# First expert gather reworked: gathered as token rows, kept in SBUF and transposed into the expert operand

A Trainium2 kernel in raw Bass, reviewed for correctness before it was run.

## The reference

~~~python
import math
import jax, jax.numpy as jnp
from jax import lax
import numpy as np
D_MODEL = 1024
BATCH = 1
SEQ = 256
DEPTH = 1
DEC_BATCH = 8
DEC_SEQ = 8
PAST_LEN = 2048
PAGE_SIZE = 128
GLA_HEADS = 4
GLA_DK = D_MODEL // 8
GLA_DV = D_MODEL // 4
GLA_KEY = GLA_HEADS * GLA_DK
GLA_VAL = GLA_HEADS * GLA_DV
GATE_RANK = 16
GATE_NORMALIZER = 16.0
GLA_CHUNK = 64
RMS_EPS = 1e-6
POOL_GROUPS = 4
POOL_WIDTH = D_MODEL // 2
POOL_GC = POOL_WIDTH // POOL_GROUPS
POOL_WINDOWS = (2, 4, 8, 16)
POOL_WMAX = 16
POOL_BUF = POOL_WMAX - 1
N_EXPERTS = 32
TOP_K = 4
D_FF = D_MODEL
SWIGLU_LIMIT = 7.0
GLU_ALPHA = 1.702
MOE_BLOCK = 128
LN_EPS = 1e-5
DEEPNORM_ALPHA = (2.0 * DEPTH) ** 0.25
DEEPNORM_BETA = (8.0 * DEPTH) ** -0.25
IN_SIZES = (GLA_KEY, GLA_KEY, GLA_VAL, GATE_RANK, GLA_VAL, POOL_WIDTH, D_MODEL, D_MODEL)
N_IN = sum(IN_SIZES)
kernel_name = 'gla_pool_gated_moe_deepnorm_step'
def _split_in(h):
    parts = []
    off = 0
    for n in IN_SIZES:
        parts.append(h[..., off:off + n])
        off += n
    return parts
def _layer_norm(x, g, b):
    xf = x.astype(jnp.float32)
    mu = jnp.mean(xf, -1, keepdims=True)
    var = jnp.mean(jnp.square(xf - mu), -1, keepdims=True)
    y = (xf - mu) * lax.rsqrt(var + LN_EPS) * g.astype(jnp.float32) + b.astype(jnp.float32)
    return y.astype(x.dtype)
def _gla_chunked(q, k, v, glog, s0):
    B, L = q.shape[:2]
    C = math.gcd(L, GLA_CHUNK)
    n = L // C
    def to_chunks(t):
        return jnp.moveaxis(t.reshape(B, n, C, *t.shape[2:]), 1, 0)
    mask = jnp.tril(jnp.ones((C, C), dtype=bool))[None, None]
    def step(s, inp):
        qc, kc, vc, gc = inp
        b = jnp.cumsum(gc, axis=1)
        b_ref = b[:, C // 2:C // 2 + 1]
        a = jnp.einsum('bihd,bjhd->bhij', qc * jnp.exp(b - b_ref), kc * jnp.exp(b_ref - b))
        a = jnp.where(mask, a, 0.0)
        o = (jnp.einsum('bhij,bjhv->bihv', a, vc)
             + jnp.einsum('bihd,bhdv->bihv', qc * jnp.exp(b), s))
        b_last = b[:, -1]
        s = (jnp.exp(b_last)[..., None] * s
             + jnp.einsum('bjhd,bjhv->bhdv', kc * jnp.exp(b_last[:, None] - b), vc))
        return s, o
    s, o = lax.scan(step, s0, (to_chunks(q), to_chunks(k), to_chunks(v), to_chunks(glog)))
    o = jnp.moveaxis(o, 0, 1).reshape(B, L, GLA_HEADS, GLA_DV)
    return o, s
def _pool_mix(u, buf, w_grp, scale):
    L = u.shape[1]
    ext = jnp.concatenate([buf.astype(jnp.float32), u.astype(jnp.float32)], axis=1)
    N = ext.shape[1]
    W = POOL_WMAX
    cs = jnp.cumsum(jnp.pad(ext, ((0, 0), (W, 0), (0, 0))), axis=1)
    cs = jnp.pad(cs, ((0, 0), (1, 0), (0, 0)))
    e = jnp.arange(N - L, N)
    outs = []
    for gi, w in enumerate(POOL_WINDOWS):
        sl = slice(gi * POOL_GC, (gi + 1) * POOL_GC)
        win_sum = cs[:, W + 1 + N - L:W + 1 + N, sl] - cs[:, W + 1 - w + N - L:W + 1 - w + N, sl]
        cnt = jnp.minimum(w, e + 1).astype(jnp.float32)[None, :, None]
        outs.append(win_sum / cnt - ext[:, N - L:, sl])
    pooled = jnp.concatenate(outs, axis=-1)
    B = pooled.shape[0]
    pooled = jnp.einsum('blgc,gcd->blgd', pooled.reshape(B, L, POOL_GROUPS, POOL_GC),
                        w_grp.astype(jnp.float32)).reshape(B, L, POOL_WIDTH)
    pooled = pooled * scale.astype(jnp.float32)
    return pooled, ext[:, N - POOL_BUF:]
def _mixer(x, s0, buf0, w_in, w_gk2, b_gk, gla_norm_w, w_branch_gla, w_pool_grp, pool_scale,
           w_branch_pool, b_gates, w_out):
    B, L, _ = x.shape
    f32 = jnp.float32
    h = x @ w_in
    q, k, v, lr, g, u, ga, gb = _split_in(h)
    q = q.astype(f32).reshape(B, L, GLA_HEADS, GLA_DK) * (GLA_DK ** -0.5)
    k = k.astype(f32).reshape(B, L, GLA_HEADS, GLA_DK)
    v = v.astype(f32).reshape(B, L, GLA_HEADS, GLA_DV)
    glog = jax.nn.log_sigmoid((lr @ w_gk2 + b_gk).astype(f32)) / GATE_NORMALIZER
    glog = glog.reshape(B, L, GLA_HEADS, GLA_DK)
    o, s_new = _gla_chunked(q, k, v, glog, s0.astype(f32))
    o = o * lax.rsqrt(jnp.mean(jnp.square(o), -1, keepdims=True) + RMS_EPS) * gla_norm_w.astype(f32)
    o = o * jax.nn.silu(g.astype(f32).reshape(B, L, GLA_HEADS, GLA_DV))
    branch_a = o.reshape(B, L, GLA_VAL).astype(x.dtype) @ w_branch_gla
    pooled, buf_new = _pool_mix(u, buf0, w_pool_grp, pool_scale)
    branch_b = pooled.astype(x.dtype) @ w_branch_pool
    gate_a = jax.nn.sigmoid(ga + b_gates[:D_MODEL])
    gate_b = jax.nn.sigmoid(gb + b_gates[D_MODEL:])
    merged = gate_a * branch_a + gate_b * branch_b
    return merged @ w_out, s_new, buf_new
def _moe(x2, w_router, b_router, w_gu, b_gu, w_down, b_down):
    M, D = x2.shape
    MK = M * TOP_K
    logits = (x2 @ w_router).astype(jnp.float32) + b_router.astype(jnp.float32)
    top_v, top_i = lax.top_k(logits, TOP_K)
    gate_w = jax.nn.softmax(top_v, axis=-1)
    flat_e = top_i.reshape(-1)
    flat_tok = jnp.arange(MK, dtype=jnp.int32) // TOP_K
    order = jnp.argsort(flat_e)
    se = flat_e[order]
    stok = flat_tok[order]
    sw = gate_w.reshape(-1)[order]
    counts = jnp.bincount(flat_e, length=N_EXPERTS)
    padded = (counts + MOE_BLOCK - 1) // MOE_BLOCK * MOE_BLOCK
    pad_end = jnp.cumsum(padded)
    pad_start = pad_end - padded
    start = jnp.cumsum(counts) - counts
    dest = pad_start[se] + jnp.arange(MK, dtype=jnp.int32) - start[se]
    n_blocks = -(-(MK + N_EXPERTS * (MOE_BLOCK - 1)) // MOE_BLOCK)
    n_rows = n_blocks * MOE_BLOCK
    row_tok = jnp.full((n_rows,), M, dtype=jnp.int32).at[dest].set(stok)
    x_pad = jnp.concatenate([x2, jnp.zeros((1, D), x2.dtype)], axis=0)
    xb = x_pad[row_tok].reshape(n_blocks, MOE_BLOCK, D)
    block_e = jnp.minimum(jnp.searchsorted(pad_end, jnp.arange(n_blocks) * MOE_BLOCK, side='right'),
                          N_EXPERTS - 1)
    def expert_block(args):
        xblk, e = args
        hh = xblk @ w_gu[e] + b_gu[e]
        gate = jnp.minimum(hh[:, :D_FF], SWIGLU_LIMIT)
        up = jnp.clip(hh[:, D_FF:], -SWIGLU_LIMIT, SWIGLU_LIMIT)
        act = (up + 1.0) * (gate * jax.nn.sigmoid(GLU_ALPHA * gate))
        return act @ w_down[e] + b_down[e]
    res = lax.map(expert_block, (xb, block_e)).reshape(n_rows, D)
    y = jnp.zeros((M, D), jnp.float32).at[stok].add(sw[:, None] * res[dest].astype(jnp.float32))
    return y.astype(x2.dtype)
def _layer(x, s0, buf0, mix_w, ln1_g, ln1_b, moe_w, ln2_g, ln2_b):
    B, L, D = x.shape
    mix, s_new, buf_new = _mixer(x, s0, buf0, *mix_w)
    h = _layer_norm(DEEPNORM_ALPHA * x + mix, ln1_g, ln1_b)
    f = _moe(h.reshape(B * L, D), *moe_w).reshape(B, L, D)
    y = _layer_norm(DEEPNORM_ALPHA * h + f, ln2_g, ln2_b)
    return y, s_new, buf_new
def setup_inputs(seed: int = 0) -> dict:
    key = jax.random.key(seed)
    ks = jax.random.split(key, 32)
    nrm = jax.random.normal
    f32 = jnp.float32
    col_scale = jnp.concatenate([jnp.full((n,), DEEPNORM_BETA if i == 2 else 1.0, f32)
                                 for i, n in enumerate(IN_SIZES)])
    return {
        'x_prompt': nrm(ks[0], (BATCH, SEQ, D_MODEL), f32),
        'x_sample': nrm(ks[1], (DEC_BATCH, DEC_SEQ, D_MODEL), f32),
        'state_gla': 0.3 * nrm(ks[2], (DEPTH, DEC_BATCH, GLA_HEADS, GLA_DK, GLA_DV), f32),
        'state_pool': nrm(ks[3], (DEPTH, DEC_BATCH, POOL_BUF, POOL_WIDTH), f32),
        'w_in': nrm(ks[4], (DEPTH, D_MODEL, N_IN), f32) * D_MODEL ** -0.5 * col_scale,
        'w_gk2': nrm(ks[5], (DEPTH, GATE_RANK, GLA_KEY), f32) * GATE_RANK ** -0.5,
        'b_gk': 0.1 * nrm(ks[6], (DEPTH, GLA_KEY), f32),
        'gla_norm_w': 1.0 + 0.02 * nrm(ks[7], (DEPTH, GLA_DV), f32),
        'w_branch_gla': nrm(ks[8], (DEPTH, GLA_VAL, D_MODEL), f32) * GLA_VAL ** -0.5,
        'w_pool_grp': nrm(ks[9], (DEPTH, POOL_GROUPS, POOL_GC, POOL_GC), f32) * POOL_GC ** -0.5,
        'pool_scale': 1.0 + 0.1 * nrm(ks[10], (DEPTH, POOL_WIDTH), f32),
        'w_branch_pool': nrm(ks[11], (DEPTH, POOL_WIDTH, D_MODEL), f32) * POOL_WIDTH ** -0.5,
        'b_gates': 0.1 * nrm(ks[12], (DEPTH, 2 * D_MODEL), f32),
        'w_out': nrm(ks[13], (DEPTH, D_MODEL, D_MODEL), f32) * D_MODEL ** -0.5 * DEEPNORM_BETA,
        'ln1_g': 1.0 + 0.02 * nrm(ks[14], (DEPTH, D_MODEL), f32),
        'ln1_b': 0.02 * nrm(ks[15], (DEPTH, D_MODEL), f32),
        'w_router': nrm(ks[16], (DEPTH, D_MODEL, N_EXPERTS), f32) * D_MODEL ** -0.5,
        'b_router': 0.01 * nrm(ks[17], (DEPTH, N_EXPERTS), f32),
        'w_gu': nrm(ks[18], (DEPTH, N_EXPERTS, D_MODEL, 2 * D_FF), f32) * D_MODEL ** -0.5,
        'b_gu': 0.02 * nrm(ks[19], (DEPTH, N_EXPERTS, 2 * D_FF), f32),
        'w_down': nrm(ks[20], (DEPTH, N_EXPERTS, D_FF, D_MODEL), f32) * D_FF ** -0.5 * DEEPNORM_BETA,
        'b_down': 0.02 * nrm(ks[21], (DEPTH, N_EXPERTS, D_MODEL), f32),
        'ln2_g': 1.0 + 0.02 * nrm(ks[22], (DEPTH, D_MODEL), f32),
        'ln2_b': 0.02 * nrm(ks[23], (DEPTH, D_MODEL), f32),
    }
def reference(x_prompt, x_sample, state_gla, state_pool, w_in, w_gk2, b_gk, gla_norm_w, w_branch_gla,
              w_pool_grp, pool_scale, w_branch_pool, b_gates, w_out, ln1_g, ln1_b, w_router, b_router,
              w_gu, b_gu, w_down, b_down, ln2_g, ln2_b):
    yp = x_prompt
    ys = x_sample
    Bp = x_prompt.shape[0]
    gla_p, pool_p, gla_s, pool_s = [], [], [], []
    for l in range(DEPTH):
        mix_w = (w_in[l], w_gk2[l], b_gk[l], gla_norm_w[l], w_branch_gla[l], w_pool_grp[l],
                 pool_scale[l], w_branch_pool[l], b_gates[l], w_out[l])
        moe_w = (w_router[l], b_router[l], w_gu[l], b_gu[l], w_down[l], b_down[l])
        s0_p = jnp.zeros((Bp, GLA_HEADS, GLA_DK, GLA_DV), jnp.float32)
        buf0_p = jnp.zeros((Bp, 0, POOL_WIDTH), jnp.float32)
        yp, sp, bp = _layer(yp, s0_p, buf0_p, mix_w, ln1_g[l], ln1_b[l], moe_w, ln2_g[l], ln2_b[l])
        ys, ss, bs = _layer(ys, state_gla[l], state_pool[l], mix_w, ln1_g[l], ln1_b[l], moe_w,
                            ln2_g[l], ln2_b[l])
        gla_p.append(sp.astype(state_gla.dtype))
        pool_p.append(bp.astype(state_pool.dtype))
        gla_s.append(ss.astype(state_gla.dtype))
        pool_s.append(bs.astype(state_pool.dtype))
    new_gla_prompt = jnp.stack(gla_p, 0)
    new_pool_prompt = jnp.stack(pool_p, 0)
    new_gla_sample = jnp.stack(gla_s, 0)
    new_pool_sample = jnp.stack(pool_s, 0)
    return (yp, ys, new_gla_prompt, new_pool_prompt, new_gla_sample, new_pool_sample)
_drawn_inputs = setup_inputs
def setup_inputs(seed=0):
    import zlib
    import numpy as np
    out = dict(_drawn_inputs(seed))
    spreads = {}
    factors = {'gla_norm_w': 4.362,
     'b_router': 3.849,
     'b_gu': 8.0,
     'b_down': 6.459,
     'ln2_g': 2.827,
     'ln2_b': 2.909}
    for name, (base, spread) in spreads.items():
        noise = np.random.default_rng([zlib.crc32(name.encode()), seed]).standard_normal(out[name].shape)
        drawn = base * np.exp(spread * noise) if base else spread * noise
        out[name] = __import__('jax').numpy.asarray(drawn.astype(out[name].dtype))
    for name, factor in factors.items():
        out[name] = (out[name] * factor).astype(out[name].dtype)
    return out
~~~

## The kernel before

This version passed the check below.

Parts that the change does not touch are left out, as marked.

~~~python
from contextlib import ExitStack
import concourse.bass as bass
from concourse import mybir
D = 1024
KC = D // 128
NP, B, L = 256, 8, 8
NS = B * L
NT = NP + NS
HEADS, DK, DV = 4, 128, 256
C = 64
PBUF = 15
NE, TOPK = 32, 4
CAP = 64
PASSES = NT // CAP
RANKS = 24
ALPHA = 2.0 ** 0.25
LIMIT, GLU_ALPHA = 7.0, 1.702
RMS_EPS, LN_EPS = 1e-6, 1e-5
TILES = [(0, 128), (128, 128), (256, 64)]
ORDER = (2, 0, 1)
RING = 8
HIGH = 8
XLOW = 10
MORE = 4
MORE_AT = 12
SLOTS = (MORE_AT + MORE) // 2
UNIT = 2048
WIDE = 2 * UNIT
MIX_UNITS = ([("k", i) for i in range(2)] + [("q", i) for i in range(2)] + [("v", i) for i in range(4)]
# ... lines 30 to 33 left out
NSPLIT = len(MIX_UNITS) - 4
UNIT_NO = {u: n for n, u in enumerate(MIX_UNITS)}
NMIX = len(MIX_UNITS)
UP_UNITS, DOWN_UNITS = KC // 2, KC // 4
EXP_UNITS = UP_UNITS + DOWN_UNITS
COL0 = {"q": 0, "k": 512, "v": 1024, "lr": 2048, "g": 2064, "u": 3088, "ga": 3600, "gb": 4624}
PRODUCTS = ([("k", i) for i in range(4)] + [("lr",)] + [("q", 0)]
# ... lines 41 to 53 left out
NO = {p: n for n, p in enumerate(PRODUCTS)}
LAST_USE = [len(range(i, len(PRODUCTS), 8)) for i in range(8)]
# ... lines 56 to 63 left out
UNIT_SEQ = {unit_at(n): n for n in range(NE * EXP_UNITS)}
PERIOD = 4
CST = {}
NCST = 0
# ... lines 68 to 96 left out
NID = NE * (PASSES - 1)
XT = 0
QR = 2560
KR = 3840
QE = 5120
KE = 6400
WLR = 7680
BB = 7680
EE = 8960
GA2 = 9216
VR = 10240
KLT = 13312
OT = 14848
WRT = GA2 + 640
OH1 = WRT + 256
FOLD = BB + 1088
SP = 17408
SS = 19456
G = 21504
SO = 24064
RMS = SO + 2048
CONST = 26624
BGU = CONST + NCST
COLS = BGU + 512
BR = COLS + 42
PACKED = BR + NE - CONST
DEC = BR + NE
MISC = DEC + 48
ARENA = MISC + 48
LONE = 8
Y = 0
RK = 3072
GW = 3552
MSK = 3648
LG = 3744
RES = 3840
OH = 4864
IDR = 5632
XGT = 5816
G1 = 7864
SLOT_T = 8376
WS = 8696
LOW1 = 8704
SG = 9728
HIGH_H = VR
LOW2 = KLT
MX = 14336
RT = 14344
ACTT = 14848
LISTS = ACTT
U1 = 15360
BDR = 15872
GWT = 16896
GWR = 17216
LOW0 = 17408
MORE_SLOTS = 18432
LN2 = MORE_SLOTS
def build(nc, x_p, x_s, state_gla, state_pool, w_gk2, w_grp,
# ... lines 155 to 159 left out
    ALU = mybir.AluOpType
    ACT = mybir.ActivationFunctionType
    ds = bass.ds
    with ExitStack() as ctx:
        def sem(name):
            return ctx.enter_context(nc.semaphore(name))
        f32r = mybir.dt.float32r
        with nc.sbuf_tensor("under_x", [128, G], f32), nc.sbuf_tensor("x_alone", [128, KC * NT], f32) as x_alone:
            pass
        with nc.sbuf_tensor("arena_r", [128, ARENA], f32r) as ar_r, \
                nc.sbuf_tensor("ring_r", [128, MORE_AT, UNIT], f32r) as ring_r:
            pass
        ar = ctx.enter_context(nc.sbuf_tensor("arena", [128, ARENA], f32))
        ring = ctx.enter_context(nc.sbuf_tensor("ring", [128, MORE_AT, UNIT], f32))
        with nc.sbuf_tensor("alone_r", [128, WIDE], f32r) as alone_r:
            pass
        alone = ctx.enter_context(nc.sbuf_tensor("alone", [128, WIDE], f32))
        top_idx = ctx.enter_context(nc.sbuf_tensor("top_idx", [128, 8], u32))
        later = ctx.enter_context(nc.sbuf_tensor("later", [1, 2, RANKS], i32))
        n_later = ctx.enter_context(nc.sbuf_tensor("n_later", [1, 8], i32))
        ps = [ctx.enter_context(nc.psum_tensor(f"bank{i}", [128, 512], f32)) for i in range(8)]
# ... lines 181 to 233 left out
        wr_rows = reg(FOLD + 320, 2 * NE, 2)
        oh1 = reg(OH1, 128)
        pool_out_p = ar[0:PBUF, SP + 1024:SP + 1536]
        pool_out_s = ar[0:NS, SS:SS + 512]
# ... lines 238 to 240 left out
        LATER_AT = SLOTS - EXP_UNITS
        wlr = reg(KE, KC * 16, KC)
        wgk2 = ar[0:16, KE + 128:KE + 640]
        lrt = ar[0:16, KE + 640:KE + 960]
        x_raw = x_alone[:, :].rearrange("p (c t) -> p c t", c=KC)
        bdn_rows = ar[0:3 * NE, BDR:BDR + D]
        bdn_parts = ar_r[0:3 * NE, RES:RES + D]
        gw3 = reg(SLOT_T, 9 * NE, 3, 3)
        gwt = ar_r[0:3 * NE, GWT:GWT + NT]
        bgu = reg(BGU, 512, 16)
        cols = reg(COLS, 42)
        dec = reg(DEC, 48, HEADS)
        brt = reg(BR, NE)
        y = reg(Y, 3 * D, 3)
        hrow = y
        h_parts = ([ar_r[:, HIGH_H + t * D:HIGH_H + (t + 1) * D] for t in range(3)],
                   [ar_r[:, at:at + D] for at in (LOW0, LOW1, LOW2)])
        xgt = reg(XGT, 2048, KC)
        onehot = ar_r[:, OH:OH + 768].rearrange("p (a t s) -> p a t s", a=2, t=3)
        ident_r = ar_r[:, IDR:IDR + 128]
        actt = reg(ACTT, 512, KC)
        g1 = reg(G1, 512, KC)
        u1 = reg(U1, 512, KC)
        sg = reg(SG, 512, KC)
        hg = reg(G1, 512)
        hu = reg(U1, 512)
        res_parts = (ar_r[:, RES:RES + D], ar_r[:, BDR:BDR + D])
        slot_t = (ar_r[:, SLOT_T:SLOT_T + NT], ar_r[:, GWT:GWT + NT])
        slot_w = reg(WS, 2)
        rank = reg(RK, 3 * PASSES * NE, 3)
        gw = reg(GW, 3 * NE, 3)
        gw_parts = [reg_r(GWR + 96 * i, 3 * NE, 3) for i in range(2)]
        msk = reg(MSK, 3 * NE, 3)
        lg = reg(LG, 3 * NE, 3)
        mx = reg(MX, 8)
        oh = reg(RT, 3 * TOPK * NE, 3, TOPK)
        lists = ar[0:1, LISTS:LISTS + 2 * NID]
# ... lines 278 to 380 left out
        y_final_0 = sem("y_final_0")
        dve_step = sem("dve_step")
        act_step = sem("act_step")
        onehot_early = sem("onehot_early")
        onehot_ready = sem("onehot_ready")
        fold_ready = sem("fold_ready")
        fold_done = sem("fold_done")
        xb_ready = sem("xb_ready")
        oh1_ready = sem("oh1_ready")
        parts_step = sem("parts_step")
        parts_ready = sem("parts_ready")
        ident_ready = sem("ident_ready")
        rows_zero = sem("rows_zero")
        bdn_high = sem("bdn_high")
        bdn_ready = sem("bdn_ready")
        gw_step = sem("gw_step")
        res_high = sem("res_high")
        gathered = sem("gathered")
        xgt_ready = sem("xgt_ready")
        slots_turned = sem("slots_turned")
        slot_ready = sem("slot_ready")
        up_used = sem("up_used")
        down_used = sem("down_used")
        hg_ready = sem("hg_ready")
        hu_ready = sem("hu_ready")
        turned = sem("turned")
        gate_ready = sem("gate_ready")
        swish_ready = sem("swish_ready")
        act_ready = sem("act_ready")
        res_ready = sem("res_ready")
        pieces = sem("pieces")
        added = sem("added")
        blk = sem("blk_step")
        def full(name):
            n = NO[name]
            return bank_full[n % 8], n // 8 + 1
        def freed(name):
# ... lines 418 to 425 left out
        LAST = {}
# ... lines 427 to 435 left out
        AFTER = {}
# ... lines 437 to 445 left out
        def parts(n):
            if n == 0:
                raw, lo = [x.rearrange("p (h c n) -> p h c n", h=2, c=KC) for x in (ring[:, 0, :], ring_r[:, 0, :])]
                return [raw, ring_r[:, HIGH, :].rearrange("p (c n) -> p c n", c=KC), lo]
            chunks = 4 if MIX_UNITS[n][0] == "bb" else KC
            return [x.rearrange("p (c n) -> p c n", c=chunks)
                    for x in (ring[:, n % RING, :], ring_r[:, HIGH + n % 2, :], ring_r[:, n % RING, :])]
# ... lines 453 to 457 left out
        POSITIONS = [MORE_AT, MORE_AT + 2, XLOW, 0, 2, HIGH, 4, 6]
        FREE_AFTER = ([None] * (MORE // 2) + [("gb", 7)] + [LAST[MIX_UNITS[-7]], LAST[MIX_UNITS[-5]]] + [LAST[("bb", 1)]]
                      + [LAST[MIX_UNITS[-3]], LAST[MIX_UNITS[-1]]])
        MIX_FILLS = [len(range(s, NMIX, RING)) if s < RING else 0 for s in range(MORE_AT + MORE)]
# ... lines 462 to 485 left out
        ROWS = [slice(0, 128), slice(0, 128), slice(NS, 128)]
        block = ctx.enter_context(nc.Block())
        @block.sync
        def _(sp):
# ... lines 490 to 492 left out
            for n, (kind, i) in enumerate(MIX_UNITS):
# ... lines 494 to 504 left out
                if n == 2 * RING:
                    sp.wait_ge(*full(("v", 3, 2)))
                    is_up, e, j = unit_at(LONE)
                    sp.dma_start(slot_view(-1), (w_gu if is_up else w_down)[e, j, :, :]).then_inc(alone_in, 16)
            def load_unit(is_up, e, j, pos, halves=False):
                signal = alone_in if pos < 0 else filled[POSITIONS[pos]]
                dst = slot_view(pos)
# ... lines 512 to 615 left out
        def _(pe):
# ... lines 617 to 622 left out
            THREE = ((0, 0), (0, 1), (1, 0))
            def split(n, half):
                pe.wait_ge(split_ready, 2 * n + half + 1)
            def weights_times(kind, i, rhs, chunks=KC, per_unit=2, between=None):
                n = UNIT_NO[(kind, i // per_unit)]
                w = parts(n)[1:]
# ... lines 629 to 804 left out
            for i in range(8):
                weights_times("bb", i, pg, chunks=4, per_unit=4)
            def turn_h(t, h_count):
                n = TILES[t][1]
                for half in range(2):
                    pe.wait_ge(h_ready, h_count + half)
                    o = claim(("ht", t, half))
                    for c in range(4):
                        f0 = (4 * half + c) * 128
                        last = nc.tensor.transpose(o[:, c * n:(c + 1) * n], hrow[0:n, t, f0:f0 + 128], ident[0:n, 0:n])
                    last.then_inc(full(("ht", t, half))[0], 1)
            def router(t, ht_count):
# ... lines 817 to 822 left out
            def ranks(t, mask_count):
                o = claim(("rk", t))
                before = ORDER[:ORDER.index(t)]
                if before:
                    pe.wait_ge(mask_ready, mask_count - 1)
                for s in before:
                    n = TILES[s][1]
                    mm(o[:, 0:NE], cst("ones", p=n), msk[0:n, s, :], start=s == ORDER[0], stop=False)
                pe.wait_ge(mask_ready, mask_count)
                n = TILES[t][1]
                mm(o[:, 0:NE], cst("upto", p=n), msk[0:n, t, :], start=not before, stop=True)\
                    .then_inc(full(("rk", t))[0], 1)
            def turn_block(j):
                pe.wait_ge(freed(("out", j, 1)), NO[("out", j, 1)] // 8 + 1)
                o = claim(("xb", j))
                for c in range(2):
                    f0 = j * 256 + c * 128
                    last = nc.tensor.transpose(o[:, c * 128:(c + 1) * 128], xr[:, 1, f0:f0 + 128], ident)
                last.then_inc(full(("xb", j))[0], 1)
            def router_block(j):
                pe.wait_ge(xb_ready, j + 1)
                for c in range(2 * j, 2 * j + 2):
                    last = mm(bank(("lg", 1))[:, 0:NE], ot[:, c, 128:256], wr_gain[:, c, :], start=c == 0, stop=c == KC - 1)
                return last
            def released(i):
                n = (i + EX0) % 8
                pe.wait_ge(bank_free[n], LAST_USE[n])
            def first_gather(tiles, chunks):
                for c in chunks:
                    for t in tiles:
                        for a in range(2):
                            mm(ex[6 + c // 4][:, (c % 4) * 128:(c % 4 + 1) * 128], h_parts[a][t][:, c * 128:(c + 1) * 128],
                               onehot[:, 0, t, :], start=t == tiles[0] and a == 0 and c % 4 == 0,
                               stop=False, skip_group_check=True)
            def last_gather(half):
                for c in range(4 * half, 4 * half + 4):
                    last = mm(ex[6 + half][:, (c % 4) * 128:(c % 4 + 1) * 128], hrow[:, 1, c * 128:(c + 1) * 128], oh1,
                              start=False, stop=True, skip_group_check=True)
                last.then_inc(gathered, 1)
            for j in range(4):
                pe.wait_ge(*unit_landed("out", j))
            samples_times("out", 0, ga, counted=merged)
            samples_times("out", 1, ga)
            for j in range(4):
                tokens_times("out", j, 0, ga)
            pe.wait_ge(fold_ready, 1)
            o = claim(("fold",))
            mm(o[:, 0:2 * NE], cst("ones"), wr_sums.rearrange("p a e -> p (a e)"), start=True, stop=True)\
                .then_inc(full(("fold",))[0], 1)
            turn_h(2, 1)
            router(2, 2)
            tokens_times("out", 0, 1, ga)
            turn_h(0, 3)
            tokens_times("out", 1, 1, ga)
            ranks(2, 2)
            router(0, 4)
            turn_block(0)
            tokens_times("out", 2, 1, ga)
            ranks(0, 3)
            turn_block(1)
            claim(("lg", 1))
            router_block(0)
            turn_block(2)
            tokens_times("out", 3, 1, ga)
            router_block(1)
            turn_block(3)
            router_block(2)
            router_block(3).then_inc(full(("lg", 1))[0], 1)
            released(6)
            pe.wait_ge(rows_zero, 1)
            pe.wait_ge(onehot_early, 1)
            pe.wait_ge(parts_ready, 2)
            first_gather(ORDER[:2], range(0, 3))
            ranks(1, 4)
            first_gather(ORDER[:2], range(3, 4))
            released(7)
            first_gather(ORDER[:2], range(4, 8))
            def count_tokens():
                o = claim(("cnt",))
                for t, (t0, n) in enumerate(TILES):
                    last = mm(o[0:1, 0:NE], cst("ones", p=n, n=1), msk[0:n, t, :], start=t == 0, stop=t == 2)
                last.then_inc(full(("cnt",))[0], 1)
            def gather_pair(pair):
                for c in range(KC):
                    for t in range(3):
                        for a in range(2):
                            last = mm(ex[6 + c // 4][:, (c % 4) * 128:(c % 4 + 1) * 128],
                                      h_parts[a][t][:, c * 128:(c + 1) * 128], onehot[:, pair, t, :],
                                      start=t == 0 and a == 0, stop=t == 2 and a == 1)
                    if c % 4 == 3:
                        last.then_inc(gathered, 1)
            def gather_half(pair, half):
                for c in range(4 * half, 4 * half + 4):
                    for t in range(3):
                        for a in range(2):
                            last = mm(ex[6 + half][:, (c % 4) * 128:(c % 4 + 1) * 128],
                                      h_parts[a][t][:, c * 128:(c + 1) * 128], onehot[:, pair, t, :],
                                      start=t == 0 and a == 0, stop=t == 2 and a == 1)
                last.then_inc(gathered, 1)
            def gather_four(half):
                for c in range(4):
                    f0 = (4 * half + c) * 128
                    for t in range(3):
                        for a in range(2):
                            last = mm(ex[6 + c // 2][:, (c % 2) * 256:(c % 2 + 1) * 256], h_parts[a][t][:, f0:f0 + 128],
                                      onehot[:, :, t, :], start=t == 0 and a == 0, stop=t == 2 and a == 1)
                last.then_inc(gathered, 1)
            def turn_slots(pair):
                for t, (t0, n) in enumerate(TILES):
                    mm(ex[5][:, t0:t0 + n], onehot[:, pair, t, :], ident_r[:, 0:n], start=True, stop=True)
                for t in range(3):
                    for a in range(2):
                        last = mm(ex[5][:, NT:NT + NE], onehot[:, pair, t, :], gw_parts[a][:, t, :],
                                  start=t == 0 and a == 0, stop=t == 2 and a == 1)
                last.then_inc(slots_turned, 1)
            def expert_up(where, block, gathers=None, between=(), after=(1, 3)):
                for j in range(UP_UNITS):
                    if gathers is not None and j % 2 == 0:
                        pe.wait_ge(xgt_ready, 2 * gathers - 1 + j // 2)
                    pos, landing = where(j)
                    pe.wait_ge(*landing)
                    w = slot_view(pos).rearrange("p (c n) -> p c n", c=2)
                    for c in range(2):
                        for i in range(2):
                            for side in range(2):
                                last = mm(ex[i][side * CAP:(side + 1) * CAP, :],
                                          xgt[:, 2 * j + c, block * CAP:(block + 1) * CAP],
                                          w[:, c, i * D + side * 512:i * D + (side + 1) * 512],
                                          start=j == 0 and c == 0, stop=j == UP_UNITS - 1 and c == 1)
# ... lines 952 to 954 left out
            def turn_up(idx):
# ... lines 956 to 961 left out
                last.then_inc(turned, 1)
            def expert_down(idx, where, between=None, out=ex[4], halves=False):
                pe.wait_ge(act_ready, idx + 1)
                for j in range(DOWN_UNITS):
# ... lines 966 to 1014 left out
            def hold_output(pieces_held, stop):
# ... lines 1016 to 1020 left out
                return last
            def first_pair(q, m=None, first=False):
                quad = q if m is None else m + q
                e = 4 * quad
# ... lines 1025 to 1047 left out
                pe.wait_ge(slot_ready, 2 * quad + 1)
                expert_down(e + 1, units(False, 4 * q + 1, m), between=lambda: turn_slots(1))
            def second_pair(q, m=None):
                quad = q if m is None else m + q
# ... lines 1052 to 1056 left out
                def gather_first():
                    pe.wait_ge(onehot_ready, quad + 3)
                    pe.wait_ge(added, 12 * quad + 6)
                    gather_four(0)
                expert_down(e, units(False, 4 * q + 2, m), between=gather_first)
                pe.wait_ge(xgt_ready, 2 * quad + 5)
                gather_four(1)
                turn_up(e + 1)
                expert_up(units(True, 4 * q + 4, m), 0, gathers=quad + 3)
                pe.wait_ge(res_ready, e + 1)
                expert_down(e + 1, units(False, 4 * q + 3, m))
            def final_pair():
                pair, e = NE // 2 - 1, NE - 2
# ... lines 1070 to 1074 left out
                def hold_one():
                    pe.wait_ge(added, 6 * pair)
                    pe.wait_ge(lower_ready, 1)
                    pe.wait_ge(gate_ready, e + 2)
                    pe.wait_ge(blk, 4 * e + 6)
                    hold_output(range(5, 6), True)
                expert_down(e, units(False, e), between=hold_one)
                expert_down(e + 1, units(False, e + 1), out=ex[2], halves=True)
                pe.wait_ge(res_ready, e + 1)
                pe.wait_ge(seeded, 5)
                for half in range(2):
                    for a, done in ((0, out_high), (1, out_ready)):
                        pe.wait_ge(done, half + 1)
                        for t in range(3):
                            t0 = (0, 128, NT - 128)[t]
                            last = mm(held[t][half][:, :], slot_t[1][:, t0:t0 + 128], res_parts[a][:, half * 512:(half + 1) * 512],
                                      start=False, stop=a == 1, skip_group_check=True)
                            if a == 1:
                                last.then_inc(last_pieces, 1)
            pe.wait_ge(oh1_ready, 1)
            pe.wait_ge(h_ready, 5)
            last_gather(0)
            pe.wait_ge(h_ready, 6)
            last_gather(1)
            released(0)
            released(1)
            expert_up(units(True, 0), 0, gathers=1, between=[count_tokens], after=(0,))
            released(2)
            released(3)
            released(4)
            first_pair(0, first=True)
            second_pair(0)
            with pe.Fori(0, NE // PERIOD - 2) as loop:
                m = pe.snap(loop)
                first_pair(1, m)
                second_pair(1, m)
            first_pair(NE // PERIOD - 1)
            final_pair()
            pe.wait_ge(lists_ready, 1)
            count = pe.value_load(n_later[0:1, 0:1], min_val=0, max_val=RANKS)
            with pe.If(count > 0):
                pe.sem_inc(pieces, 6)
                with pe.Fori(0, count) as loop:
                    b = pe.snap(loop)
                    pe.wait_ge(added, b * 6 + 6 * (NE // 2))
                    pe.wait_ge(onehot_ready, b + NE // 4 + 2)
                    gather_pair(0)
# ... lines 1122 to 1130 left out
        def _(act):
            A = nc.scalar.activation
# ... lines 1133 to 1137 left out
            def high_part(n, half):
                if n == 0 and half == 0:
                    act.wait_ge(first_half_in, 16)
                else:
                    act.wait_ge(filled[n % RING], 16 * (n // RING + 1))
                raw, hi, _ = parts(n)
                A(half_of(hi, half), half_of(raw, half), ACT.Copy).then_inc(high_ready, 1)
            def high_after(p):
                act.wait_ge(*full(p))
                for n, half in AFTER.get(p, ()):
                    high_part(n, half)
            for i in range(4):
                act.wait_ge(x_in[i // 2], 16)
                A(xt[0][:, 2 * i:2 * i + 2, :], x_raw[:, 2 * i:2 * i + 2, :], ACT.Copy).then_inc(xt_high, 1)
            high_part(0, 0)
            high_part(0, 1)
            act.wait_ge(small_in, 16 * 2)
            A(wlr_parts[0].rearrange("p c (r n) -> p c r n", n=16), wlr.unsqueeze(2).broadcast_to([128, KC, 8, 16]),
              ACT.Copy).then_inc(wlr_high, 1)
            high_part(1, 0)
            high_part(1, 1)
            act.wait_ge(xt_high, 4)
            A(x_pair[:, :, 0:NS], xt[0][:, :, NP:NT], ACT.Copy).then_inc(x_pair_high, 1)
            for i in range(4):
                act.wait_ge(*full(("k", i)))
                A(k[:, i, :], bank(("k", i))[:, 0:NT], ACT.Copy).then_inc(freed(("k", i)), 1)
                high_after(("k", i))
            act.wait_ge(*full(("lr",)))
            A(lrt, bank(("lr",))[0:16, 0:NT], ACT.Copy).then_inc(lr_ready, 1)
            act.wait_ge(lr_ready, 1)
            act.sem_inc(freed(("lr",)), 1)
# ... lines 1169 to 1193 left out
            for t, (t0, n) in enumerate(TILES):
                act.wait_ge(*full(("kt", t)))
                A(klt[:, t, :] if t < 2 else klt_s[0:NS, :], bank(("kt", t))[0:n, :], ACT.Copy).then_inc(klt_ready, 1)
            act.wait_ge(klt_ready, 3)
            for t in range(2):
# ... lines 1199 to 1202 left out
            for h in range(HEADS):
# ... lines 1204 to 1214 left out
                for vc in range(2):
                    act.wait_ge(*full(("o", h, vc)))
                    A(sq[:, vc, :], bank(("o", h, vc))[:, 0:NT], ACT.Square).then_inc(sq_ready, 1)
                    A(ot[:, 2 * h + vc, :], bank(("o", h, vc))[:, 0:NT], ACT.Copy).then_inc(freed(("o", h, vc)), 1)
                for i in (2 * h, 2 * h + 1):
                    act.wait_ge(*full(("ga", i)))
# ... lines 1221 to 1231 left out
            for half in range(2):
                A(o_parts[0][:, 4 * half:4 * half + 4, :], ot[:, 4 * half:4 * half + 4, :], ACT.Copy).then_inc(o_high, 1)
            act.wait_ge(pads_zero, 1)
            for i in range(4):
# ... lines 1236 to 1245 left out
            for name, dst, n in ((("up",), pool_out_p, PBUF), (("us",), pool_out_s, NS)):
                act.wait_ge(*full(name))
                A(dst, bank(name)[0:n, :], ACT.Copy).then_inc(pool_out_ready, 1)
            act.wait_ge(pool_out_ready, 2)
            for name in (("up",), ("us",)):
# ... lines 1251 to 1288 left out
            A(rstd, mv[:, 1:2], ACT.Sqrt, bias=eps_ln).then_inc(std_ready, 1)
            def keep_pair(pair, count):
                s0 = pair * 128
                for half in range(2):
                    act.wait_ge(gathered, 2 * count - 1 + half)
                    A(xgt[:, 4 * half:4 * half + 4, s0:s0 + 128], ex[6 + half][:, :].rearrange("p (c s) -> p c s", s=128),
                      ACT.Copy).then_inc(xgt_ready, 1)
            def keep_half(pair, half, count):
                s0 = pair * 128
                act.wait_ge(gathered, 2 * count - 1 + half)
                A(xgt[:, 4 * half:4 * half + 4, s0:s0 + 128], ex[6 + half][:, :].rearrange("p (c s) -> p c s", s=128),
                  ACT.Copy).then_inc(xgt_ready, 1)
            def keep_four(half, count):
                act.wait_ge(gathered, 2 * count - 1 + half)
                for i in range(2):
                    c0 = 4 * half + 2 * i
                    last = A(xgt[:, c0:c0 + 2, :], ex[6 + i][:, :].rearrange("p (c s) -> p c s", s=256), ACT.Copy)
                last.then_inc(xgt_ready, 1)
            def keep_slots(pair, count, experts):
                act.wait_ge(slots_turned, count)
                for half, e in enumerate(experts):
                    p0 = half * CAP
                    A(slot_w[p0:p0 + CAP, pair:pair + 1], ex[5][p0:p0 + CAP, ds(NT + e, 1)], ACT.Copy)
                A(slot_t[pair], ex[5][:, 0:NT], ACT.Copy).then_inc(slot_ready, 1)
            def keep_gate(idx):
                if not (isinstance(idx, int) and idx == 0):
                    act.wait_ge(act_ready, idx)
                act.wait_ge(up_used, (idx + 1) * UP_UNITS)
                A(hg, ex[0][:, :], ACT.Copy).then_inc(hg_ready, 1)
            def swish(idx):
                act.wait_ge(gate_ready, idx + 1)
                A(sg[:, :, :], g1[:, :, :], ACT.Sigmoid, scale=GLU_ALPHA).then_inc(swish_ready, 1)
            def keep_output(idx, pair, half, count):
# ... lines 1322 to 1324 left out
                for side in range(2):
                    last = A(res_parts[0][p0:p0 + CAP, side * 512:(side + 1) * 512],
                             ex[4][side * CAP:(side + 1) * CAP, :], ACT.Copy, scale=slot_w[p0:p0 + CAP, pair:pair + 1])
                last.then_inc(res_high, 1)
            def quad_of_blocks(quad, first=False, last=False):
                e = quad * 4
                swish(e)
# ... lines 1332 to 1345 left out
                if last:
                    act.wait_ge(added, 6 * (NE // 2 - 1))
                    for i in range(5):
# ... lines 1349 to 1352 left out
                        elif i == 4:
                            act.wait_ge(hu_ready, NE)
                        A(held[t][half][ROWS[t], :], y[0:n, t, half * 512:(half + 1) * 512], ACT.Copy).then_inc(seeded, 1)
                    swish(e + 3)
                    keep_output(e + 2, 1, 0, quad * 2 + 2)
                    act.wait_ge(down_used, NE * DOWN_UNITS)
                    for side in range(2):
                        A(res_parts[0][CAP:, side * 512:(side + 1) * 512], ex[2][side * CAP:(side + 1) * CAP, :],
                          ACT.Copy, scale=slot_w[CAP:, 1:2]).then_inc(out_high, 1)
                else:
                    keep_four(0, quad + 3)
                    keep_output(e + 2, 1, 0, quad * 2 + 2)
                    keep_four(1, quad + 3)
                    swish(e + 3)
                    keep_gate(e + 4)
                    keep_output(e + 3, 1, 1, quad * 2 + 2)
            for i, t in enumerate(ORDER):
                n = TILES[t][1]
                act.wait_ge(max_ready, i + 1)
                A(sm[0:n, t, :], lg[0:n, t, 0:4], ACT.Exp).then_inc(soft4_ready, 1)
            keep_pair(0, 1)
            act.wait_ge(bdn_in, 48)
            A(bdn_parts, bdn_rows, ACT.Copy).then_inc(bdn_high, 1)
            keep_gate(0)
            quad_of_blocks(0, first=True)
            with act.Fori(1, NE // 4 - 1) as quad:
                quad_of_blocks(act.snap(quad))
            quad_of_blocks(NE // 4 - 1, last=True)
            act.wait_ge(lists_ready, 1)
            count = act.value_load(n_later[0:1, 0:1], min_val=0, max_val=RANKS)
            with act.If(count > 0):
                act.wait_ge(out_ready, 2)
                act.sem_inc(res_high, 1)
                with act.Fori(0, count) as loop:
                    b = act.snap(loop)
                    e = act.value_load(later[0:1, 1, ds(b, 1)], min_val=0, max_val=NE - 1)
                    keep_pair(0, b + NE // 4 + 2)
                    keep_slots(0, b + NE // 2 + 1, (e,))
                    keep_gate(b + NE)
# ... lines 1392 to 1403 left out
        def _(dve):
            V = nc.vector
# ... lines 1406 to 1666 left out
            def split_h(i, t):
                n = TILES[t][1]
                dve.wait_ge(h_ready, 2 * i + 2)
                V.tensor_copy(h_parts[0][t][0:n, :], hrow[0:n, t, :]).then_inc(parts_step, 1)
                dve.wait_ge(parts_step, i + 1)
                V.tensor_tensor(h_parts[1][t][0:n, :], hrow[0:n, t, :], h_parts[0][t][0:n, :], ALU.subtract)\
                    .then_inc(parts_ready, 1)
            V.tensor_copy(ident_r, ident).then_inc(ident_ready, 1)
            dve.wait_ge(merged, 8)
            for part in h_parts:
# ... lines 1677 to 1754 left out
            def keep_up(idx):
                if not (isinstance(idx, int) and idx == 0):
                    dve.wait_ge(act_ready, idx)
                dve.wait_ge(up_used, (idx + 1) * UP_UNITS)
                V.tensor_copy(hu, ex[1][:, :]).then_inc(hu_ready, 1)
            def gated(idx, e, base, actt_read=None):
                dve.wait_ge(turned, idx + 1)
# ... lines 1762 to 1778 left out
            def add_pieces(pair, part):
                for i in range(3 * part, 3 * part + 3):
# ... lines 1781 to 1783 left out
                    piece = y[0:n, t, half * 512:(half + 1) * 512]
                    V.tensor_tensor(piece, piece, ex[5 + i % 3][128 - n:, :], ALU.add).then_inc(added, 1)
            def low_output(idx, pair, half):
                dve.wait_ge(res_high, idx + 1)
# ... lines 1788 to 1801 left out
            def start_output():
                for i in range(6):
                    t, f0 = i // 2, i % 2 * 512
                    n = TILES[t][1]
                    dve.wait_ge(yb_full, i + 1)
                    V.scalar_tensor_tensor(y[0:n, t, f0:f0 + 512], hrow[0:n, t, f0:f0 + 512], ALPHA,
                                           ex[5 + i % 3][128 - n:, :], ALU.mult, ALU.add).then_inc(yb_used, 1)
            def quad_of_blocks(quad, first=False, last=False):
                e = quad * 4
                gated(e, e, e * 4)
# ... lines 1812 to 1830 left out
                    make_onehot(e + 6, 1).then_inc(onehot_ready, 1)
                add_pieces(quad * 2, 0)
                keep_up(e + 3)
                add_pieces(quad * 2, 1)
                if not last:
                    low_output(e + 2, 1, 0)
                gated(e + 3, e + 3, e * 4 + 12, actt_read=(e + 3) * DOWN_UNITS if last else None)
                if last:
                    low_output(e + 2, 1, 0)
                    for side in range(2):
                        f0 = side * 512
                        dve.wait_ge(out_high, side + 1)
                        V.scalar_tensor_tensor(res_parts[1][CAP:, f0:f0 + 512], ex[2][side * CAP:(side + 1) * CAP, :],
                                               slot_w[CAP:, 1:2], res_parts[0][CAP:, f0:f0 + 512],
                                               ALU.mult, ALU.subtract).then_inc(out_ready, 1)
                else:
                    keep_up(e + 4)
                    low_output(e + 3, 1, 1)
            for p in range(1, PASSES):
                last = V.tensor_scalar(rank[:, :, p * NE:(p + 1) * NE], rank[:, :, 0:NE], -float(CAP * p), None, ALU.add)
            link(last)
            split_h(2, 1)
            dve.wait_ge(soft4_ready, 3)
            for t, (t0, n) in enumerate(TILES):
                last = V.reduce_sum(rsum[0:n, t:t + 1], sm[0:n, t, :], mybir.AxisListType.X)
            link(last)
            for t, (t0, n) in enumerate(TILES):
                last = V.reciprocal(rsum[0:n, t:t + 1], rsum[0:n, t:t + 1])
            link(last)
            for t, (t0, n) in enumerate(TILES):
                last = V.tensor_scalar(sm[0:n, t, :], sm[0:n, t, :], rsum[0:n, t:t + 1], None, ALU.mult)
            link(last)
            for t, (t0, n) in enumerate(TILES):
                last = V.tensor_tensor(oh[0:n, t, :, :], oh[0:n, t, :, :],
                                       sm[0:n, t, :].unsqueeze(2).broadcast_to([n, TOPK, NE]), ALU.mult)
            link(last)
            for t, (t0, n) in enumerate(TILES):
# ... lines 1868 to 1904 left out
            V.memset(lower[0:NS, 0:NS], 0.0)
            V.tensor_copy(lower[0:NS, NS:], ident[0:NS, 0:NS]).then_inc(lower_ready, 1)
            keep_up(0)
            quad_of_blocks(0, first=True)
# ... lines 1909 to 1975 left out
INPUTS = ["x_prompt", "x_sample", "state_gla", "state_pool", "w_gk2", "w_pool_grp",
          "ln1_g", "ln1_b", "w_router", "w_gu", "w_down", "b_down", "ln2_g", "ln2_b"]
OUTPUTS = [(1, NP, D), (B, L, D), (1, 1, HEADS, DK, DV), (1, 1, PBUF, 512), (1, B, HEADS, DK, DV), (1, B, PBUF, 512)]
def laid_out(given):
    import numpy as np
    a = {name: np.asarray(value) for name, value in given.items()}
    def chunks(w):
        return w.reshape(-1, 128, w.shape[1]).swapaxes(0, 1).reshape(128, -1)
    x = np.concatenate([a["x_prompt"].reshape(NP, D), a["x_sample"].reshape(NS, D)])
# ... lines 1985 to 2007 left out
def kernel(**inputs):
# ... lines 2009 to 2016 left out
    for name, a in named:
        arrays[f"in_{name}"] = a
        args.append(nc.dram_tensor(f"in_{name}", a.shape, _mybir.dt.from_np(a.dtype), kind="ExternalInput").ap())
    for i, shape in enumerate(OUTPUTS):
        args.append(nc.dram_tensor(f"out_{i}", shape, _mybir.dt.float32, kind="ExternalOutput").ap())
# ... lines 2022 to 2025 left out
~~~

## The change

The first gather of expert inputs used many narrow matmuls that produced the transposed layout directly, with the features as the stationary operand. The new version keeps the one-hot matrix stationary and streams 512 feature columns at a time, so each half of the gathered rows fills one PSUM bank with few wide matmuls. ACT evacuates one half and DVE the other into the still idle second-pair half of `xgt`. PE then transposes the eight blocks into banks `ex[2]` and `ex[3]`, and ACT copies them to `xgt[:, :, 0:128]`.

~~~diff
--- before.py
+++ after.py
@@ -255,8 +255,9 @@
         hrow = y
         h_parts = ([ar_r[:, HIGH_H + t * D:HIGH_H + (t + 1) * D] for t in range(3)],
                    [ar_r[:, at:at + D] for at in (LOW0, LOW1, LOW2)])
         xgt = reg(XGT, 2048, KC)
+        xg_rows = xgt[:, :, 128:256]
         onehot = ar_r[:, OH:OH + 768].rearrange("p (a t s) -> p a t s", a=2, t=3)
         ident_r = ar_r[:, IDR:IDR + 128]
         actt = reg(ACTT, 512, KC)
         g1 = reg(G1, 512, KC)
@@ -395,8 +396,10 @@
         bdn_ready = sem("bdn_ready")
         gw_step = sem("gw_step")
         res_high = sem("res_high")
         gathered = sem("gathered")
+        rows_kept = sem("rows_kept")
+        rows_turned = sem("rows_turned")
         xgt_ready = sem("xgt_ready")
         slots_turned = sem("slots_turned")
         slot_ready = sem("slot_ready")
         up_used = sem("up_used")
@@ -846,20 +849,22 @@
                 return last
             def released(i):
                 n = (i + EX0) % 8
                 pe.wait_ge(bank_free[n], LAST_USE[n])
-            def first_gather(tiles, chunks):
-                for c in chunks:
+            def gather_rows(tiles):
+                for half in range(2):
                     for t in tiles:
                         for a in range(2):
-                            mm(ex[6 + c // 4][:, (c % 4) * 128:(c % 4 + 1) * 128], h_parts[a][t][:, c * 128:(c + 1) * 128],
-                               onehot[:, 0, t, :], start=t == tiles[0] and a == 0 and c % 4 == 0,
-                               stop=False, skip_group_check=True)
-            def last_gather(half):
-                for c in range(4 * half, 4 * half + 4):
-                    last = mm(ex[6 + half][:, (c % 4) * 128:(c % 4 + 1) * 128], hrow[:, 1, c * 128:(c + 1) * 128], oh1,
-                              start=False, stop=True, skip_group_check=True)
-                last.then_inc(gathered, 1)
+                            mm(ex[6 + half][:, :], onehot[:, 0, t, :], h_parts[a][t][:, half * 512:(half + 1) * 512],
+                               start=t == tiles[0] and a == 0, stop=False, skip_group_check=True)
+            def last_rows(half):
+                mm(ex[6 + half][:, :], oh1, hrow[:, 1, half * 512:(half + 1) * 512], start=False, stop=True,
+                   skip_group_check=True).then_inc(gathered, 1)
+            def turn_rows(half):
+                pe.wait_ge(rows_kept, half + 1)
+                for c in range(4):
+                    last = nc.tensor.transpose(ex[2 + half][:, c * 128:(c + 1) * 128], xg_rows[:, 4 * half + c, :], ident)
+                last.then_inc(rows_turned, 1)
             for j in range(4):
                 pe.wait_ge(*unit_landed("out", j))
             samples_times("out", 0, ga, counted=merged)
             samples_times("out", 1, ga)
@@ -891,13 +896,11 @@
             released(6)
             pe.wait_ge(rows_zero, 1)
             pe.wait_ge(onehot_early, 1)
             pe.wait_ge(parts_ready, 2)
-            first_gather(ORDER[:2], range(0, 3))
+            released(7)
+            gather_rows(ORDER[:2])
             ranks(1, 4)
-            first_gather(ORDER[:2], range(3, 4))
-            released(7)
-            first_gather(ORDER[:2], range(4, 8))
             def count_tokens():
                 o = claim(("cnt",))
                 for t, (t0, n) in enumerate(TILES):
                     last = mm(o[0:1, 0:NE], cst("ones", p=n, n=1), msk[0:n, t, :], start=t == 0, stop=t == 2)
@@ -1092,16 +1095,18 @@
                             if a == 1:
                                 last.then_inc(last_pieces, 1)
             pe.wait_ge(oh1_ready, 1)
             pe.wait_ge(h_ready, 5)
-            last_gather(0)
+            last_rows(0)
             pe.wait_ge(h_ready, 6)
-            last_gather(1)
+            last_rows(1)
+            released(2)
+            turn_rows(0)
+            released(3)
+            turn_rows(1)
             released(0)
             released(1)
             expert_up(units(True, 0), 0, gathers=1, between=[count_tokens], after=(0,))
-            released(2)
-            released(3)
             released(4)
             first_pair(0, first=True)
             second_pair(0)
             with pe.Fori(0, NE // PERIOD - 2) as loop:
@@ -1369,9 +1374,14 @@
             for i, t in enumerate(ORDER):
                 n = TILES[t][1]
                 act.wait_ge(max_ready, i + 1)
                 A(sm[0:n, t, :], lg[0:n, t, 0:4], ACT.Exp).then_inc(soft4_ready, 1)
-            keep_pair(0, 1)
+            act.wait_ge(gathered, 1)
+            A(xg_rows[:, 0:4, :], ex[6][:, :].rearrange("p (c n) -> p c n", n=128), ACT.Copy).then_inc(rows_kept, 1)
+            for half in range(2):
+                act.wait_ge(rows_turned, half + 1)
+                A(xgt[:, 4 * half:4 * half + 4, 0:128], ex[2 + half][:, :].rearrange("p (c s) -> p c s", s=128),
+                  ACT.Copy).then_inc(xgt_ready, 1)
             act.wait_ge(bdn_in, 48)
             A(bdn_parts, bdn_rows, ACT.Copy).then_inc(bdn_high, 1)
             keep_gate(0)
             quad_of_blocks(0, first=True)
@@ -1845,8 +1855,10 @@
                                                ALU.mult, ALU.subtract).then_inc(out_ready, 1)
                 else:
                     keep_up(e + 4)
                     low_output(e + 3, 1, 1)
+            dve.wait_ge(gathered, 2)
+            V.tensor_copy(xg_rows[:, 4:8, :], ex[7][:, :].rearrange("p (c n) -> p c n", n=128)).then_inc(rows_kept, 1)
             for p in range(1, PASSES):
                 last = V.tensor_scalar(rank[:, :, p * NE:(p + 1) * NE], rank[:, :, 0:NE], -float(CAP * p), None, ALU.add)
             link(last)
             split_h(2, 1)
~~~

## The check

The check is the build for the chip, then a run in the instruction-level simulator with its race detector on. The run must end, and the outputs must be finite and agree with the reference within bounds. The ways it can end:

A. it passes
B. a data race: two accesses to the same memory (SBUF, PSUM or DRAM) that nothing orders, a PSUM bank conflict among them
C. a semaphore race: a wait that different increments can meet, or an increment or clear that is not ordered with a wait and can change what the wait sees
D. deadlock or hang: instructions wait on each other for ever, whether the build finds the cycle, the simulator stops, or the run times out
E. NaN or inf turns up in an output or on the way
F. wrong values: finite, but they differ from the reference by more than the check allows
G. a read of memory that was never written or still holds another tile's data, or an access out of bounds
H. the build refuses the kernel: no space, an operand or instruction that the hardware rules do not allow, or a check of the builder such as low-precision accumulation
I. the chip stops the program with an error

## The review, before the run

**Least trusted: `rows_kept`.** Two engines increment it.
- ACT runs `act.wait_ge(gathered, 1)`, copies `ex[6]` to `xg_rows[:, 0:4, :]` and adds 1.
- DVE runs `dve.wait_ge(gathered, 2)`, copies `ex[7]` to `xg_rows[:, 4:8, :]` and adds 1.

PE consumes it with `pe.wait_ge(rows_kept, half + 1)`. The wait for 2 needs both increments and is sound. The wait for 1 in `turn_rows(0)` needs ACT's increment, because it transposes chunks 0 to 3, yet DVE's increment meets it equally well.

Nothing orders the two increments:
- PE issues `last_rows(1)` after `h_ready` 6 without waiting for ACT's copy.
- DVE waits only for PE.
- Before its copy, ACT must finish three `Exp` steps behind `max_ready`.

If ACT is late, DVE raises the count to 1 and PE transposes rows that ACT has not written.

Timing probably favours ACT. Its copy starts one fp32 matmul of 512 columns earlier, and each copy takes roughly 0.6 µs. The values may therefore come out right in a run, but a detector that asks which increments can meet a wait has an unordered pair here. Elsewhere in the code shown, `out_high` (ACT) and `out_ready` (DVE) are separate, and `small_in` and `bdn_in` wait for a full total. One semaphore per half would close this.

**Deadlock through the moved `released` calls.** `released(i)` waits for every use of a bank, so it must not precede that bank's last claim.
- By the order of PE claims, the last products are `xb 1`, `lg 1`, `xb 2`, `out 3 1`, `xb 3`, `rk 1`, `cnt`, `gwt`, on consecutive banks.
- The old code released 6, 7, 0 and 1 before `count_tokens`, so `cnt` is on `ex[2]` to `ex[5]` and `rk 1` on `ex[1]` to `ex[4]`. Moving `released(7)` above `ranks(1, 4)` is therefore safe.
- Moving `released(2)` and `released(3)` above `count_tokens` is safe if `cnt` is on `ex[4]` or `ex[5]`. The natural alignment, with the oldest bank at `ex[6]`, gives `ex[4]`. `EX0` is not shown, so a small risk remains.

**Deadlock through DVE's new wait.** `gathered` 2 needs `oh1_ready`, `h_ready` 6, mask 4 and `parts_ready` 2. `split_h(2, 1)` just below already waits for `h_ready` 6. The others appear to be signalled earlier in DVE's program, though those lines are hidden.

**PSUM reuse.**
- `ex[6]` and `ex[7]`: PE has waited for `rows_kept` 2 before any later gather writes them. Safe.
- `ex[2]` and `ex[3]`: `expert_up` waits for `xgt_ready` 1 and 2, which ACT raises after reading them, before `turn_up` can overwrite. Safe.
- While ACT reads `ex[6]`, PE writes `ex[7]`. While ACT reads `ex[2]`, PE writes `ex[3]`. These are different banks.

**SBUF reuse.** `xg_rows` is `xgt[:, :, 128:256]`. Its next writers are ACT's later gather copies, after `rows_turned` 2, so PE's reads are done. Earlier mixer tenants of that range are finished before `gathered`, by PE order and DVE's `h_ready`.

**Counts.** `gathered` still rises by 2 and `xgt_ready` by 2, so every later formula holds. `rows_turned` is incremented by PE alone and read by ACT as 1 then 2.

**Accumulation.** Each bank has one `start` matmul covering all 512 columns, then three f32r parts and one fp32 matmul without it. Columns and partitions match throughout. The old code also mixed f32r and fp32 in one group.

**Layout.** Rows are slot by feature. Block `4 * half + c` transposes to feature by slot and lands in `xgt[:, 4 * half + c, 0:128]`, as before. The transposes are fp32 with the fp32 `ident`, like `turn_h`.

**Padding.** Tile 2 still uses the zeroed part rows behind `rows_zero`.

Chances: A 7%, B 6%, C 78%, D 5%, E 0.5%, F 1%, G 1%, H 1%, I 0.5%.

Forecast: C.

## The result

The version failed with a semaphore race.

~~~text
SemaphoreRace: DVE (I-5562) increments semaphore 238:rows_kept from 1 to 2 and is not ordered after PE (I-2680)'s wait for it >= 1, which can be met by Activation (I-4553) (incremented it to 1) and also by this update: on hardware the wait may pass after either.
~~~

## The repair

A later version passed the same check. Against the failing version:

~~~diff
--- before.py
+++ after.py
@@ -391,19 +391,19 @@
         parts_step = sem("parts_step")
         parts_ready = sem("parts_ready")
         ident_ready = sem("ident_ready")
         rows_zero = sem("rows_zero")
         bdn_high = sem("bdn_high")
         bdn_ready = sem("bdn_ready")
         gw_step = sem("gw_step")
         res_high = sem("res_high")
         gathered = sem("gathered")
-        rows_kept = sem("rows_kept")
+        rows_kept = [sem(f"rows_kept{i}") for i in range(2)]
         rows_turned = sem("rows_turned")
         xgt_ready = sem("xgt_ready")
         slots_turned = sem("slots_turned")
         slot_ready = sem("slot_ready")
         up_used = sem("up_used")
         down_used = sem("down_used")
         hg_ready = sem("hg_ready")
         hu_ready = sem("hu_ready")
         turned = sem("turned")
@@ -854,19 +854,19 @@
                 for half in range(2):
                     for t in tiles:
                         for a in range(2):
                             mm(ex[6 + half][:, :], onehot[:, 0, t, :], h_parts[a][t][:, half * 512:(half + 1) * 512],
                                start=t == tiles[0] and a == 0, stop=False, skip_group_check=True)
             def last_rows(half):
                 mm(ex[6 + half][:, :], oh1, hrow[:, 1, half * 512:(half + 1) * 512], start=False, stop=True,
                    skip_group_check=True).then_inc(gathered, 1)
             def turn_rows(half):
-                pe.wait_ge(rows_kept, half + 1)
+                pe.wait_ge(rows_kept[half], 1)
                 for c in range(4):
                     last = nc.tensor.transpose(ex[2 + half][:, c * 128:(c + 1) * 128], xg_rows[:, 4 * half + c, :], ident)
                 last.then_inc(rows_turned, 1)
             for j in range(4):
                 pe.wait_ge(*unit_landed("out", j))
             samples_times("out", 0, ga, counted=merged)
             samples_times("out", 1, ga)
             for j in range(4):
                 tokens_times("out", j, 0, ga)
@@ -1370,19 +1370,19 @@
                     keep_four(1, quad + 3)
                     swish(e + 3)
                     keep_gate(e + 4)
                     keep_output(e + 3, 1, 1, quad * 2 + 2)
             for i, t in enumerate(ORDER):
                 n = TILES[t][1]
                 act.wait_ge(max_ready, i + 1)
                 A(sm[0:n, t, :], lg[0:n, t, 0:4], ACT.Exp).then_inc(soft4_ready, 1)
             act.wait_ge(gathered, 1)
-            A(xg_rows[:, 0:4, :], ex[6][:, :].rearrange("p (c n) -> p c n", n=128), ACT.Copy).then_inc(rows_kept, 1)
+            A(xg_rows[:, 0:4, :], ex[6][:, :].rearrange("p (c n) -> p c n", n=128), ACT.Copy).then_inc(rows_kept[0], 1)
             for half in range(2):
                 act.wait_ge(rows_turned, half + 1)
                 A(xgt[:, 4 * half:4 * half + 4, 0:128], ex[2 + half][:, :].rearrange("p (c s) -> p c s", s=128),
                   ACT.Copy).then_inc(xgt_ready, 1)
             act.wait_ge(bdn_in, 48)
             A(bdn_parts, bdn_rows, ACT.Copy).then_inc(bdn_high, 1)
             keep_gate(0)
             quad_of_blocks(0, first=True)
             with act.Fori(1, NE // 4 - 1) as quad:
@@ -1851,19 +1851,19 @@
                         f0 = side * 512
                         dve.wait_ge(out_high, side + 1)
                         V.scalar_tensor_tensor(res_parts[1][CAP:, f0:f0 + 512], ex[2][side * CAP:(side + 1) * CAP, :],
                                                slot_w[CAP:, 1:2], res_parts[0][CAP:, f0:f0 + 512],
                                                ALU.mult, ALU.subtract).then_inc(out_ready, 1)
                 else:
                     keep_up(e + 4)
                     low_output(e + 3, 1, 1)
             dve.wait_ge(gathered, 2)
-            V.tensor_copy(xg_rows[:, 4:8, :], ex[7][:, :].rearrange("p (c n) -> p c n", n=128)).then_inc(rows_kept, 1)
+            V.tensor_copy(xg_rows[:, 4:8, :], ex[7][:, :].rearrange("p (c n) -> p c n", n=128)).then_inc(rows_kept[1], 1)
             for p in range(1, PASSES):
                 last = V.tensor_scalar(rank[:, :, p * NE:(p + 1) * NE], rank[:, :, 0:NE], -float(CAP * p), None, ALU.add)
             link(last)
             split_h(2, 1)
             dve.wait_ge(soft4_ready, 3)
             for t, (t0, n) in enumerate(TILES):
                 last = V.reduce_sum(rsum[0:n, t:t + 1], sm[0:n, t, :], mybir.AxisListType.X)
             link(last)
             for t, (t0, n) in enumerate(TILES):
~~~

## Why

The fault is one counter with two producers and a wait below the total. ACT copies `ex[6]` into `xg_rows[:, 0:4, :]` and ends with `.then_inc(rows_kept, 1)`. DVE copies `ex[7]` into `xg_rows[:, 4:8, :]` and ends with the same `.then_inc(rows_kept, 1)`. PE calls `turn_rows(0)` and then `turn_rows(1)`, each opening with `pe.wait_ge(rows_kept, half + 1)`, so it waits for 1 and then for 2.

The wait for 2 is met only when both copies are done. The wait for 1 guards the transposes of chunks 0 to 3, which ACT alone writes. The value 1 only says that one of the two copies has finished, not which one.

Nothing orders DVE's increment after PE's wait for 1:
- DVE waits for `gathered` 2, and the increment to 2 sits on the matmul in `last_rows(1)`.
- PE issues `last_rows(1)` before `turn_rows(0)`. DVE's wait can therefore be met while PE is still ahead of its wait for 1.
- ACT's increment needs only `gathered` 1, plus ACT's own program order. That order includes three `Exp` steps behind `max_ready`.
- Neither copy waits for the other.

The message follows from this. In the run, Activation incremented first (`incremented it to 1`), and DVE then went `from 1 to 2`. The order the author needed is the one that occurred. The detector objects because PE's `wait for it >= 1` could also have been met by DVE's update: `on hardware the wait may pass after either`. The finding concerns the missing order; no wrong value was observed.

The repair makes `rows_kept` a list of two semaphores. ACT increments `rows_kept[0]`, DVE increments `rows_kept[1]`, and PE waits with `pe.wait_ge(rows_kept[half], 1)`. Each semaphore now has one increment from one engine and one wait. A wait for half 0 can be met only by the copy that wrote half 0. This cures the fault itself, because the dependency PE needs is now the one it waits on.

PE's second wait still follows its first in program order. Both copies are therefore known to be done after `turn_rows(1)` has passed its wait, as before, so the later reuse of `ex[6]` and `ex[7]` stays covered.

All four edited places belong to this one change. The repair leaves the rest of the rework alone: the wide gather into `ex[6]` and `ex[7]`, the moved `released(7)`, `released(2)` and `released(3)`, the use of `ex[2]` and `ex[3]` for the transposes, and the `xgt[:, :, 128:256]` scratch. The repaired version passed with all of these in place, so none of them was a further fault for this check.

The evidence does not settle how far apart the two increments were in the run, or whether ACT can fall behind DVE on a chip. A single semaphore with DVE's copy held back until PE had passed its first wait would also order the increments, but it would serialise work meant to overlap. No run of that variant is shown.

## On a chip

It can do harm on a chip: if DVE's increment arrives first, PE can transpose chunks 0 to 3 of `xg_rows` before ACT has finished writing them, and wrong rows can then reach `xgt` for the first gather with no error from the semaphores. This rests on the code, on the tool's words `on hardware the wait may pass after either`, and on the Trainium skill, "Trainium Architecture — The Big Picture", which says engines run in parallel and synchronise only through semaphores. How often ACT would be late is not shown, and no chip run is shown.

## The review in hindsight

The review was right and named the cause and the letter. The deciding step was to list every increment of the new semaphore by engine and then test each wait value separately: "The wait for 1 in `turn_rows(0)` needs ACT's increment, … yet DVE's increment meets it equally well." It then checked that nothing orders the two, by noting that PE issues `last_rows(1)` without waiting for ACT's copy. It also kept likely timing apart from order: it guessed that ACT would come first, which the message confirms for the simulated run, and did not treat that as safety.

The deadlock doubt about `released(2)` and `released(3)` before `count_tokens` was left open because `EX0` was not visible. The repaired version keeps those moves and passes, which closes it.

One small flaw: the review says `small_in` and `bdn_in` "wait for a full total", but the transfers that increment them are in lines left out, so that comparison was not established. The argument did not depend on it.

## What to carry to other kernels

When work that one engine did is split between two engines, recheck every semaphore they now share. With equal increments, a wait below the total tells how many have arrived and not whose, so where it stands for one particular producer's work, something else must fix their order. Consider a semaphore for each producer, or a wait for the full total; in a loop, check too that no producer's next increment can stand in for one that the wait counts. The Trainium skill, "DMA: Bandwidth & Descriptors", reports the same arithmetic for two DMAs in flight on one semaphore. A simulated run in which the right engine happens to come first does not supply the missing order.
